# A change to a kernel

A Trainium2 kernel in raw Bass. Each change is traced through the code before it is run; then its result is given, and at the end why.

## The inputs

From the reference program:

~~~python
D_MODEL = 1024
BATCH = 1
SEQ = 256
DEPTH = 2
D_FF = 2816
FFN_HALF = 0.5
DN_HEAD_DIM = 128
DN_HEADS = D_MODEL // 128
DN_WIDTH = DN_HEADS * DN_HEAD_DIM
DN_CONV = 4
DN_CHUNK = 64
SB_HEAD_DIM = 128
SB_HEADS = D_MODEL // 128
SB_WIDTH = SB_HEADS * SB_HEAD_DIM
SB_BLOCK = 128
IN_SIZES = (3 * DN_WIDTH, DN_WIDTH, DN_HEADS, DN_HEADS, SB_WIDTH, SB_WIDTH, SB_WIDTH, D_MODEL, D_MODEL)
N_IN = 4 * DN_WIDTH + 2 * DN_HEADS + 3 * SB_WIDTH + 2 * D_MODEL
RMS_EPS = 1e-6
L2_EPS = 1e-6
GRID_W = 64
Q_BLOCK = 128
ROPE_THETA = 10000.0
EPS = 1e-6
MLA_HEADS = 6
MLA_NOPE = 64
MLA_ROPE = 32
MLA_V = 64
MLA_Q_RANK = 256
MLA_KV_RANK = 128
GQA_HEADS = 6
GQA_KV_HEADS = 2
GQA_DIM = 64
GMLP_GROUPS = 4
GMLP_DIM = 64
GMLP_CHUNK = 128
W_A = MLA_HEADS * MLA_V
W_B = GQA_HEADS * GQA_DIM
W_C = GMLP_GROUPS * GMLP_DIM
D_MIX = W_A + W_B + W_C
IN_SPLITS = (MLA_Q_RANK, MLA_KV_RANK, MLA_ROPE, W_B, GQA_KV_HEADS * GQA_DIM, GQA_KV_HEADS * GQA_DIM, 2 * W_C)
D_IN = 1568
MEM_HEADS = 4
def setup_inputs(seed=0):
    out = dict(first_inputs(seed))
    for name, value in second_inputs(seed + 1).items():
        if name != "x":
            out[name + "_2"] = value
    return out
def setup_inputs(seed=0):
    import zlib
    import numpy as np
    out = dict(_drawn_inputs(seed))
    spreads = {}
    factors = {'mla_q_norm_2': 3.368,
     'gqa_q_norm_2': 4.169,
     'gqa_k_norm_2': 4.681,
     'gmlp_v_norm_2': 3.744,
     'gmlp_b_s_2': 4.189,
     'mem_x_norm_2': 8.0,
     'mem_kv_norm_2': 8.0,
     'ffn_conv_b_2': 8.0}
    for name, (base, spread) in spreads.items():
        noise = np.random.default_rng([zlib.crc32(name.encode()), seed]).standard_normal(out[name].shape)
        drawn = base * np.exp(spread * noise) if base else spread * noise
        out[name] = __import__('jax').numpy.asarray(drawn.astype(out[name].dtype))
    for name, factor in factors.items():
        out[name] = (out[name] * factor).astype(out[name].dtype)
    return out
~~~

## The kernel

This version passes the check below. Parts that the changes do not touch are left out, as marked.

~~~python
from contextlib import ExitStack
from itertools import chain
import numpy as np
import concourse.bass as bass
from concourse import mybir
F32 = mybir.dt.float32
F32R = mybir.dt.float32r
ALU = mybir.AluOpType
ACT = mybir.ActivationFunctionType
AX_X = mybir.AxisListType.X
P = 128
D = 1024
S = 256
ST = S // P
KB = D // P
DFF = 2816
# ... lines 17 to 23 left out
HEADS = 8
H = P // 2
CHUNK = P
NPAIR = HEADS // 2
# ... lines 28 to 36 left out
MLA_DK, NOPE, ROPE = 96, 64, 32
MIX2_UNITS = 9 + 4 + 4 + 2 + 2
LAYER2_TURNS = (MIX2_UNITS + FFN_UNITS) // RING
V2_MIX, V2_CQ, V2_CKV, V2_GQ, V2_GK, V2_ON, V2_MEMX, V2_MEMKV, V2_FFN, V2_CB, V2_BS = 0, 8, 10, 11, 12, 13, 21, 29, 37, 45, 89
# ... lines 41 to 53 left out
def constants():
    c = np.zeros((P, CONST_TOTAL), np.float32)
    def put(name, value):
        at, w = CONST_AT[name]
# ... lines 58 to 71 left out
        later, earlier = (j, i) if n == 0 else (i, j)
        put(f"inv{n}", (-1.0 if n == 0 else 1.0) * ((j // (2 * s) == i // (2 * s)) & ((later // s) % 2 == 1) & ((earlier // s) % 2 == 0)).astype(np.float32).reshape(2, H, 2, H)[[0, 1], :, [0, 1]].reshape(P, H))
    before = (j < i).astype(np.float32)
# ... lines 75 to 77 left out
    def table(d_rot):
        t = np.arange(S, dtype=np.float32)
        row, col = np.floor(t / 64), t % 64
# ... lines 81 to 95 left out
class Steps:
    def __init__(self, names):
        self.names = list(names)
        assert len(set(self.names)) == len(self.names)
        self.count = len(self.names)
    def at(self, stage, name):
        return self.count * stage + (self.names.index(name) + 1)
class Own:
# ... lines 104 to 108 left out
    def link(self, ins):
        self.n += 1
        ins.then_inc(self.sem, 1)
        self.eng.wait_ge(self.sem, self.n)
LEVELS = 6
FRONT_PE = Steps(["rows", "keys", "gram", "scores", "values"])
FRONT_ACT = Steps(["silu", "norms", "down", "up"])
FRONT_DVE = Steps(["diff", "first", "xinv", "attn", "yinv"])
DELTA_PE = Steps(["turned"] + sum([[f"p{i}"] + (["eg"] if i == 2 else []) + [f"q{i}"] for i in range(LEVELS)], [])
                 + ["uw", "kv0", "ws1", "o", "osum"])
DELTA_ACT = Steps(["blocks", "uw", "query", "osq", "ors"])
DELTA_DVE = Steps(sum([[f"p{i}", f"y{i}"] + ([f"x{i}"] if i + 1 < LEVELS else []) for i in range(LEVELS)], [])
                  + ["qdec", "s0", "v1", "osq"])
PRE_ACT = Steps(["sq", "rs"])
SB_PE = Steps(["z", "tri", "pv"])
SB_ACT = Steps(["soft", "w", "o"])
SB_DVE = Steps(["nsp", "ex", "o"])
ROWS_ACT = Steps(["ln", "eg", "high"])
ROWS_DVE = Steps(["y", "g", "beg", "low", "cols"])
# ... lines 128 to 133 left out
M2_ACT = Steps(["sq", "gv", "rs", "wst", "gelu", "vrs", "qa", "kk", "kv", "e0"]
               + sum([[f"pt{b}"] + ([f"e{b + 1}"] if b + 1 < M2_BATCHES else []) + (["seg2", "seg0"] if b == M2_SEG_AFTER else [])
                      for b in range(M2_BATCHES)], []) + ["seg1"])
# ... lines 137 to 139 left out
ME_BATCHES = 2
ME_ORDER = [f"{kind}{b}" for kind in "stv" for b in range(ME_BATCHES)]
ME_PE = Steps(ME_ORDER)
ME_ACT = Steps([f"{kind}{b}" for kind in ("e", "pt", "oh") for b in range(ME_BATCHES)])
ME_DVE = Steps(["q0", "q1"] + [f"{kind}{b}" for kind in ("mx", "pn", "ol") for b in range(ME_BATCHES)])
# ... lines 145 to 149 left out
GATE_PAIR, UP_PAIR, SECOND_UP = 2, 0, 0
FIRST_SILU, SECOND_SILU = 7, 1
UNSCALED_AT = 4
# ... lines 153 to 161 stand in the diff
LAST = [("wb", c) for c in range(4)] + [("wo", c) for c in range(4)]
MIX1_ORDER = FIRST + sum(DELTA_BG, []) + sum(SB_BG, []) + LAST
MIX1_UNITS = len(MIX1_ORDER)
# ... lines 165 to 168 left out
FRONT_WEIGHT = [2, 2]
DELTA_WEIGHT = [2] + [1] * 12 + [1.3, 1, 1, 1.5, 2]
# ... lines 171 to 176 left out
DELTA_PLAN = sum((plan(numbers(units), (DELTA_WEIGHT if at else FRONT_WEIGHT + DELTA_WEIGHT)) for at, units in enumerate(DELTA_BG)), [])
# ... lines 178 to 184 left out
    kind, c = MIX1_ORDER[r]
# ... lines 186 to 195 left out
def build_program(nc, a, const, out):
    ctx = ExitStack()
    with ctx:
# ... lines 199 to 202 left out
        ps = ctx.enter_context(nc.psum_tensor("ps", [P, 8, 512], F32))
# ... lines 204 to 211 left out
        qT = sb("qT", [P, KB, S])
        kT = sb("kT", [P, KB, S])
        vT = sb("vT", [P, KB, S])
        zT = sb("zT", [P, KB, S])
        tok = sb("tok", [P, ST, D])
        sq = sb("sq", [P, 2, 512])
        rs = sb("rs", [P, 2, 512])
        decay, attn, yinv = (sb(n, [P, 512]) for n in ("decay", "attn", "yinv"))
        quad = sb("quad", [P, 4, 512])
        u_v, w_k, k_dec, q_dec = (quad[:, i, :] for i in range(4))
        levels = sb("levels", [P, 4, 512])
        xinv, plev, mlev, lmat = (levels[:, i, :] for i in range(4))
        whole = mlev
        x_half, p_half, y_half = (buf[:, 0:S] for buf in (xinv, plev, yinv))
# ... lines 226 to 230 left out
        vec2 = sb("vec2", [P, 3 * P])
        beta_r, g_r, eg_r = (sb(n, [HEADS, S]) for n in ("beta_r", "g_r", "eg_r"))
        select = sb("select", [P, HEADS], F32R)
        tcol = sb("tcol", [P, 4, ST, HEADS])
        norms = sb("norms", [P, 6, 4])
        hcol = sb("hcol", [HEADS, 4])
        gcol = sb("gcol", [P, 4])
# ... lines 238 to 240 left out
        row = sb("row", [P, S])
        negmax = sb("negmax", [P, 2, 4])
        psum_p = sb("psum_p", [P, 2, 4])
# ... lines 244 to 254 left out
        def cc(name):
            at, w = CONST_AT[name]
            return cst[:, at:at + w]
        def over(ap, n, axis=1):
            v = ap.unsqueeze(axis)
            shape = list(v.shape)
            shape[axis] = n
            return v.to_broadcast(shape)
# ... lines 263 to 266 left out
        roots = tok[:].rearrange("p t (k n) -> p (t k) n", n=S)
# ... lines 268 to 298 left out
        fr_pe, fr_act, fr_dve = sem("front_pe"), sem("front_act"), sem("front_dve")
# ... lines 300 to 324 left out
        def _(sp):
# ... lines 326 to 357 left out
            def rows(w, l, r0, n):
                return of_layer(w, l)[:, bass.ds(r0, n), :].rearrange("o (k p) n -> p (o k) n", p=P)
            def ffn(w_in, w_out, l, b, between=None):
                gate = lambda k, c, bb=0: load(b + bb, k, cols(w_in, l, 256 * c, 256), 8, 256)
                up = lambda k, c, bb=0: load(b + bb, k, cols(w_in, l, DFF + 256 * c, 256), 8, 256)
                down = lambda k, c, bb=0: load(b + bb, k, rows(w_out, l, 256 * c, 256), 2, D)
# ... lines 364 to 382 left out
            for l in range(DEPTH):
                b = LAYER1_TURNS * l
                ffn("ffn1_w_in", "ffn1_w_out", l, b, rest_of_constants if l == 0 else None)
                for r in range(MIX1_UNITS):
                    kind, _, c0, n = mix1_unit(r)
# ... lines 388 to 390 left out
            with sp.Fori(0, DEPTH) as l:
# ... lines 392 to 398 left out
                sp.dma_start(lmat[:, 0:S], of_layer("gmlp_v_norm_2", l).partition_broadcast(P).rearrange("p o n -> p (o n)")).then_inc(vec_loaded, 16)
# ... lines 400 to 439 left out
        def _(pool):
# ... lines 441 to 459 left out
        def _(pe):
# ... lines 461 to 473 left out
            def product(dst, pairs, first=True, last=True):
# ... lines 475 to 567 left out
            def ffn(f, b, gate_read, G0, next_n=None, last_up=None, vectors=None):
                F0 = NCH * f
                def up(bb, k, bank):
                    wide(bb, k, bank).then_inc(unit_done, 1)
                def down(bb, k, first, last):
# ... lines 573 to 575 left out
                    for at, (n, t) in enumerate(PIECE_ORDER):
# ... lines 577 to 580 left out
                        pairs = []
# ... lines 582 to 639 left out
            def unit1_parts(l, b, r):
                kind, c, _, n = mix1_unit(r)
# ... lines 642 to 664 left out
            def pre(l, c):
                pe.wait_ge(pre_act, PRE_ACT.at(NPAIR * l + c, "sq"))
# ... lines 667 to 669 left out
            def delta(l):
# ... lines 671 to 683 left out
                def front(c):
                    row_of(row_blocks[0], c, 4, fr_pe)
                    pe.wait_ge(fr_act, FRONT_ACT.at(NPAIR * l + c, "silu"))
                    for p in range(4):
                        ins = nc.tensor.transpose(blk(3, p), tile(kT, c, p), ident)
                    ins.then_inc(fr_pe, 1)
                    for p in range(4):
                        ins = mm(blk(2, p), tile(kT, c, p), tile(kT, c, p), start=True, stop=True)
                    ins.then_inc(fr_pe, 1)
                def scores(c):
                    for p in range(4):
                        ins = mm(blk(5, p), tile(kT, c, p), tile(qT, c, p), start=True, stop=True)
                    ins.then_inc(fr_pe, 1)
                def values(c):
                    pe.wait_ge(fr_dve, FRONT_DVE.at(NPAIR * l + c, "diff"))
                    for p in range(4):
                        ins = nc.tensor.transpose(blk(4, p), tile(vT, c, p), ident)
                    ins.then_inc(fr_pe, 1)
# ... lines 702 to 712 left out
                for c in range(NPAIR):
                    g = NPAIR * l + c
                    wa = lambda name: pe.wait_ge(dl_act, DELTA_ACT.at(g, name))
                    wv = lambda name: pe.wait_ge(dl_dve, DELTA_DVE.at(g, name))
                    wf = lambda name: pe.wait_ge(fr_dve, FRONT_DVE.at(g, name))
                    if c:
                        output_sums(c - 1)
                    wf("first")
                    for p, h in halves_of:
                        ins = mm(part(ps[:, 2, :], p, h), part(p_half, p, h), cc("half")[ROWS[h], :], start=True, stop=True)
                    ins.then_inc(dl_pe, 1)
                    yield
                    for i in range(LEVELS):
                        if i:
                            wv(f"y{i - 1}")
                        else:
                            wf("yinv")
# ... lines 730 to 792 left out
            def stick(l, c):
                g = NPAIR * l + c
                wa = lambda name: pe.wait_ge(sb_act, SB_ACT.at(g, name))
                wv = lambda name: pe.wait_ge(sb_dve, SB_DVE.at(g, name))
# ... lines 797 to 825 left out
            def with_units(steps, todo, parts):
                unit = None
                for at, _ in enumerate(steps):
                    for r, part in todo[at] if at < len(todo) else ():
                        if part == 0:
                            unit = parts(r)
                        next(unit)
# ... lines 833 to 902 left out
            def mixer2(l, b, q):
                wa = lambda name: pe.wait_ge(m2_act, M2_ACT.at(l, name))
                wv = lambda name: pe.wait_ge(m2_dve, M2_DVE.at(l, name))
# ... lines 906 to 926 left out
                product(ps[:, 1, S:2 * S], [(col(w, c, P, P), hb(c)) for c in range(KB)]).then_inc(unit_done, 1)
                pe.wait_ge(h_ready, 4 * q + 8)
                turn_row(3 * l + 3 * DEPTH, MIX2_ROW)
                for u in (2, 3):
                    arrived(b, u)
                    w = weights(u, 4, 384)
                    for j in range(3):
                        pairs = []
# ... lines 935 to 953 left out
                mm(ps[:, 3, :], cc("halves"), flat(kT[:, 5:7, :]), start=True, stop=True).then_inc(m2_pe, 1)
# ... lines 955 to 964 left out
                mm(ps[:, 3, :], cc("rot"), flat(qT[:, 2:4, :]), start=True, stop=True).then_inc(m2_pe, 1)
# ... lines 966 to 1015 left out
                def attention():
# ... lines 1017 to 1087 left out
            def memory(l, b, q):
                wa = lambda name: pe.wait_ge(me_act, ME_ACT.at(l, name))
                wv = lambda name: pe.wait_ge(me_dve, ME_DVE.at(l, name))
# ... lines 1091 to 1146 left out
        def _(act):
# ... lines 1148 to 1150 left out
            def split(b, k, width=UNIT):
# ... lines 1152 to 1154 left out
                fn(hi[:, slot, 0:width], raw[:, slot, 0:width], ACT.Copy).then_inc(hi_ready, 1)
# ... lines 1156 to 1184 left out
            def take_row(e, bank):
                act.wait_ge(row_turned, e + 1)
                fn(row[:], ps[:, bank, 0:S], ACT.Copy).then_inc(row_ready, 1)
# ... lines 1188 to 1195 left out
            def ffn(f, b, bank_of_first=0):
                F0 = NCH * f
                def silu(j, src=halves(GATE_PAIR)):
# ... lines 1199 to 1213 left out
            def evac1(l, r):
                kind, c, _, n = mix1_unit(r)
# ... lines 1216 to 1231 left out
                fn(dst, v, ACT.Copy).then_inc(bank_free[bank], 1)
# ... lines 1233 to 1236 left out
            def silu_pair(l, c):
# ... lines 1238 to 1242 left out
                ins.then_inc(fr_act, 1)
                act.preload_act_table_set(LOGS)
            def pre_squares(l, c):
# ... lines 1246 to 1249 left out
                fn(levels[:, 1, :].rearrange("p (k n) -> p k n", n=S), kT[:, sl, :], ACT.Square).then_inc(pre_act, 1)
# ... lines 1251 to 1253 left out
            def delta(l):
                two = lambda v: v.rearrange("p (k n) -> p k n", n=S)
                sums, root, inverse = (norms[:, i, :] for i in range(3))
                def key_norms(c):
                    act.wait_ge(fr_pe, FRONT_PE.at(NPAIR * l + c, "keys"))
                    for p in range(4):
                        of = slice(p * P, (p + 1) * P)
                        ins = fn(xinv[:, of], ps[:, 3, of], ACT.Square, accum_out=norms[:, 0, p:p + 1])
                    own.link(ins)
                    own.link(fn(sums, sums, ACT.Ln, bias=eps_t[:, 0:1]))
                    fn(root, sums, ACT.Exp, scale=-0.5)
                    fn(inverse, sums, ACT.Exp, scale=-1.0).then_inc(fr_act, 1)
                def decays(c):
                    act.wait_ge(fr_dve, FRONT_DVE.at(NPAIR * l + c, "diff"))
                    fn(lmat[:], lmat[:], ACT.Exp, scale=-1.0).then_inc(fr_act, 1)
                    fn(decay[:], decay[:], ACT.Exp).then_inc(fr_act, 1)
                def output_roots(c):
                    act.wait_ge(dl_pe, DELTA_PE.at(NPAIR * l + c, "osum"))
# ... lines 1272 to 1279 stand in the diff
                    sl = slice(2 * c, 2 * c + 2)
                    wp = lambda name: act.wait_ge(dl_pe, DELTA_PE.at(g, name))
                    wv = lambda name: act.wait_ge(dl_dve, DELTA_DVE.at(g, name))
                    if c:
                        output_roots(c - 1)
                    for _ in range(1 + 2 * (LEVELS - 1)):
                        yield
                    wv(f"y{LEVELS - 2}")
# ... lines 1288 to 1295 left out
                    fn(w_k[:], ps[:, 5, :], ACT.Copy).then_inc(dl_act, 1)
                    wv("qdec")
                    fn(ps[:, 6:8, S:2 * S], qT[:, sl, :], ACT.Square, scale=QUERY_EPS).then_inc(dl_act, 1)
# ... lines 1299 to 1305 left out
                        key_norms(c + 1)
                    yield
                    if c + 1 < NPAIR:
                        decays(c + 1)
                    wp("o")
                    fn(two(sq[:, 0, :]), ps[:, 6:8, 0:S], ACT.Square).then_inc(dl_act, 1)
                    if c + 1 == NPAIR:
                        pre_roots(l, 0)
                    yield
                    if c + 1 == NPAIR:
                        output_roots(c)
                    yield
            def stick(l, c):
                g = NPAIR * l + c
                wp = lambda name: act.wait_ge(sb_pe, SB_PE.at(g, name))
                wv = lambda name: act.wait_ge(sb_dve, SB_DVE.at(g, name))
# ... lines 1322 to 1330 left out
                fn(soft, soft, ACT.Ln, bias=1.0).then_inc(sb_act, 1)
# ... lines 1332 to 1346 left out
                if c == 0:
                    act.wait_ge(unit_done, RING * b_of(l) + (MIX1_ORDER.index(("sk", 3)) + RING + 1))
                fn(hT_h[:, sl, :], ps[:, 6, :].rearrange("p (k n) -> p k n", n=S), ACT.Copy).then_inc(sb_act, 1)
                yield
            def with_units(steps, todo, b, evac, split=split):
                late = []
                at = 0
                while True:
                    for r in late:
                        evac(r)
                    late = []
                    if next(steps, "end") == "end":
                        break
                    for r, part in todo[at] if at < len(todo) else ():
                        if part == 0:
                            if r - 2 in late:
                                late.remove(r - 2)
                                evac(r - 2)
                            split(b, r + 2)
                        if part == PARTS - 1:
                            late.append(r)
                    at += 1
# ... lines 1369 to 1373 left out
            def mixer1(l, b, gain):
# ... lines 1375 to 1385 left out
                for g in range(4):
                    act.wait_ge(exact_ready, 4 * l + (g + 1))
                    sl = slice(2 * g, 2 * g + 2)
                    fn(hT_h[:, sl, :], exact[:, sl, :], ACT.Copy).then_inc(exact_high, 1)
# ... lines 1390 to 1398 left out
                fn(beta_r[:, :], ps[0:HEADS, B_AT % 2, 0:S], ACT.Exp, scale=-1.0).then_inc(bank_free[B_AT % 2], 1)
# ... lines 1400 to 1406 left out
                fn(e, e, ACT.Ln, bias=1.0).then_inc(rows_act, 1)
# ... lines 1408 to 1473 left out
            def mixer2(l, b, q):
                wp = lambda name: act.wait_ge(m2_pe, M2_PE.at(l, name))
                wv = lambda name: act.wait_ge(m2_dve, M2_DVE.at(l, name))
                sig = lambda ins: ins.then_inc(m2_act, 1)
                two = lambda v: v.rearrange("p (k n) -> p k n", n=S)
                scaled = lambda i: act.wait_ge(unit_scaled, 3 * l + i)
# ... lines 1480 to 1533 left out
                def mem_out(r):
# ... lines 1535 to 1537 left out
                    fn(dst, two(ps[:, 7 - m, :]), ACT.Copy).then_inc(mem_kv, 1)
                segs = ((0, 384), (384, 768), (768, D))
                spare = levels[:].rearrange("p (t k) n -> p t (k n)", t=ST)
                def segment(i):
# ... lines 1542 to 1545 left out
                    own.link(fn(rstd[:, 2 * i:2 * i + 2], ss[:, 2 * i:2 * i + 2], ACT.Ln, bias=e1, scale=1.0 / (c1 - c0)))
                    sig(fn(rstd[:, 2 * i:2 * i + 2], rstd[:, 2 * i:2 * i + 2], ACT.Exp, scale=-0.5))
                def early(beta):
                    if beta == M2_SEG_AFTER:
                        wv(f"o{beta - 1}")
                        segment(2)
                        segment(0)
                def out_highs(i0, i1):
# ... lines 1554 to 1566 stand in the diff
                    if kind == "s":
                        wv(f"mx{beta}")
# ... lines 1569 to 1575 stand in the diff
                        sig(fn(pts[w], ps[:, bank[w]:bank[w] + 2, :].rearrange("p b (k n) -> p (b k) n", n=S), ACT.Copy))
                        if beta == M2_BATCHES - 1:
                            last()
                    else:
                        after(beta)
                    yield
            def memory(l, b, n, q):
                wp = lambda name: act.wait_ge(me_pe, ME_PE.at(l, name))
                wv = lambda name: act.wait_ge(me_dve, ME_DVE.at(l, name))
                sig = lambda ins: ins.then_inc(me_act, 1)
                two = lambda v: v.rearrange("p (k n) -> p k n", n=S)
# ... lines 1587 to 1589 left out
                for g in range(1, 3):
                    high_pair(q + 3, g, gain2(V2_MEMX), o_h, MEMORY_BANKS[g])
                enter(3 * l + (3 * DEPTH + 1), n, q + 3, gain2(V2_MEMX), MEMORY_BANKS, MEMORY_ROW, 3, lambda i: split(b, 19 + i), o_h)
# ... lines 1593 to 1599 stand in the diff
                def silu(j, dst):
                    act.wait_ge(gate_used, G0 + j + 1)
                    act.wait_ge(act_ready, F0 + j + 1)
                    fn(dst, decay[:].rearrange("p (k n) -> p k n", n=S), ACT.Silu).then_inc(sil_ready, 1)
                silu(0, in_one(FIRST_SILU))
                split(b, 4)
                split(b, 5)
                silu(1, in_one(SECOND_SILU))
# ... lines 1608 to 1657 left out
            fn(result[:, 1, 0:D // 2], result[:, 1, 0:D // 2], ACT.Copy, scale=rstd[:, 1:2]).then_inc(last_half, 1)
# ... lines 1659 to 1661 left out
        def _(dve):
            own = Own(dve, dve_own)
            V = nc.vector
            tt, stt, ts = V.tensor_tensor, V.scalar_tensor_tensor, V.tensor_scalar
# ... lines 1666 to 1684 left out
            def columns(n, dst, tiles, bank=7):
                dve.wait_ge(vec_taken, n + 1)
                V.tensor_copy(dst, ps[:, bank, 0:tiles * P]).then_inc(vec_ready, 1)
# ... lines 1688 to 1703 left out
            def ffn(f, b, e, bank_of_first=0, lows=None, take_vectors=None, scale_memory=None):
                F0 = NCH * f
                def chunk(bb, kg, ku, kd, j, parts=act_parts, one_gate=None, one_up=None):
                    gate, up = one_gate or halves(GATE_PAIR), one_up or halves(UP_PAIR)
# ... lines 1708 to 1718 left out
                    halve(h, l_, up).then_inc(act_ready, 1)
# ... lines 1720 to 1732 left out
            def evac1(l, b, r, blocks=(0, 1)):
                kind, c, _, n = mix1_unit(r)
# ... lines 1735 to 1755 left out
                elif kind == "wa":
                    dve.wait_ge(gates_ready, l + 1)
                    tt(zT[:, sl, :], zT[:, sl, :], src, ALU.mult).then_inc(bank_free[bank], 1)
# ... lines 1759 to 1769 left out
            def pre_norm(l, c):
                dve.wait_ge(pre_act, PRE_ACT.at(NPAIR * l + c, "rs"))
                q, k = qT[:, 2 * c:2 * c + 2, :], kT[:, 2 * c:2 * c + 2, :]
                rq, rk = (ps[:, 2 + i, :].rearrange("p (k n) -> p k n", n=S) for i in range(2))
                stt(out=q, in0=q, scalar=gcol[:, 0:1], in1=rq, op0=ALU.mult, op1=ALU.mult)
                stt(out=k, in0=k, scalar=vec1[:, V1_SBK:V1_SBK + 1], in1=rk, op0=ALU.mult, op1=ALU.mult).then_inc(pre_dve, 1)
            def delta(l):
                four = lambda v: v.rearrange("p (k n) -> p k n", n=P)
# ... lines 1778 to 1785 stand in the diff
                    return column(kind, c).unsqueeze(3).to_broadcast([P, 2, ST, P])
                def differences(c):
                    dve.wait_ge(fr_pe, FRONT_PE.at(NPAIR * l + c, "rows"))
                    own.link(tt(tiles(decay[:]), tiles(ps[:, 4, :]), along(1, c), ALU.subtract))
                    ts(lmat[:], decay[:], 0.0, None, ALU.max)
# ... lines 1791 to 1807 stand in the diff
                    dve.wait_ge(fr_act, FRONT_ACT.at(NPAIR * l + c, "up"))
                    dve.wait_ge(fr_pe, FRONT_PE.at(NPAIR * l + c, "scores"))
                    tt(attn[:], decay[:], ps[:, 5, :], ALU.mult).then_inc(fr_dve, 1)
                def outputs(c):
# ... lines 1812 to 1814 left out
                    own.link(stt(out=t1, in0=t1, scalar=vec1[:, V1_ON:V1_ON + 1], in1=two(rs[:, 0, :]), op0=ALU.mult, op1=ALU.mult))
# ... lines 1816 to 1824 left out
                for c in range(NPAIR):
                    g = NPAIR * l + c
                    sl = slice(2 * c, 2 * c + 2)
                    wp = lambda name: dve.wait_ge(dl_pe, DELTA_PE.at(g, name))
                    wa = lambda name: dve.wait_ge(dl_act, DELTA_ACT.at(g, name))
                    wp("turned")
                    tt(compact(y_half), over(cc("half"), 4), compact(ps[:, 2, 0:S]), ALU.add).then_inc(fr_dve, 1)
                    yield
                    for i in range(LEVELS):
                        wp(f"p{i}")
                        if i + 1 < LEVELS:
                            tt(compact(p_half), compact(ps[:, 2, 0:S]), over(cc(f"inv{i + 1}"), 4), ALU.mult).then_inc(dl_dve, 1)
                        else:
                            V.tensor_copy(p_half[0:H, :], ps[0:H, 2, 0:S]).then_inc(dl_dve, 1)
                        if i == 0 and c:
                            outputs(c - 1)
                        elif i == 1 and c:
# ... lines 1842 to 1850 stand in the diff
                        wp(f"q{i}")
                        if i + 1 < LEVELS:
                            tt(y_half, y_half, ps[:, 2, 0:S], ALU.subtract).then_inc(dl_dve, 1)
                            tt(x_half, x_half, ps[:, 5, 0:S], ALU.subtract).then_inc(dl_dve, 1)
                        else:
                            ts(four(whole[0:H, :])[:, :, H:P], compact(ps[0:H, 2, 0:S]), -1.0, None, ALU.mult).then_inc(dl_dve, 1)
                        yield
                    wp("eg")
                    tt(two(q_dec[:]), qT[:, sl, :], two(ps[:, 6, :]), ALU.mult).then_inc(dl_dve, 1)
# ... lines 1860 to 1862 left out
                    V.tensor_copy(state[:, :, :], ps[:, 4, 0:S].rearrange("p (i n) -> p i n", i=2)).then_inc(dl_dve, 1)
# ... lines 1864 to 1883 left out
            def stick(l, c):
                g = NPAIR * l + c
                wp = lambda name: dve.wait_ge(sb_pe, SB_PE.at(g, name))
                wa = lambda name: dve.wait_ge(sb_act, SB_ACT.at(g, name))
                sl = slice(2 * c, 2 * c + 2)
                two = lambda v: v.rearrange("p (k n) -> p k n", n=S)
# ... lines 1890 to 1893 left out
                tt(pair(neg), pair(neg), over(cc("sbneg"), 2), ALU.mult).then_inc(sb_dve, 1)
                yield
                wp("tri")
                stt(out=pair(soft), in0=ps[:, 4:6, 0:384], scalar=0.0, in1=over(cc("sbadd"), 2), op0=ALU.min, op1=ALU.add).then_inc(sb_dve, 1)
# ... lines 1898 to 1901 left out
                tt(hT_l[:, sl, :], two(ps[:, 6, :]), hT_h[:, sl, :].bitcast(F32), ALU.subtract).then_inc(sb_dve, 1)
                yield
            def with_units(steps, todo, l, b, late):
                for at, _ in enumerate(steps):
                    if late:
                        evac1(l, b, *late.pop(0))
                    for r, part in todo[at] if at < len(todo) else ():
                        while part == 0 and late and late[0][0] <= r - 2:
                            evac1(l, b, *late.pop(0))
                        if part == PARTS - 1:
                            late += [(r, (0,)), (r, (1,))] if mix1_unit(r)[0] in ("q", "k", "v") else [(r,)]
                while late:
                    evac1(l, b, *late.pop(0))
            def mixer1(l, b):
# ... lines 1916 to 1936 left out
                ts(y, ps[h8, A_AT % 2, 0:S], hcol[:, 0:1], None, ALU.add).then_inc(rows_dve, 1)
# ... lines 1938 to 1954 left out
                    ins = tt(part[ROW_LOW:ROW_LOW + HEADS], r_[:, :], part[0:HEADS].bitcast(F32), ALU.subtract)
                ins.then_inc(rows_dve, 1)
# ... lines 1957 to 1963 stand in the diff
                for r in range(MIX1_UNITS - len(LAST), MIX1_UNITS):
                    evac1(l, b, r)
# ... lines 1966 to 1968 left out
            V.memset(whole, 0.0).then_inc(zeros_ready, 1)
            V.memset(stage[:], 0.0).then_inc(zeroed, 1)
            V.memset(eps_t[:, 1:2], EPS * P * EPS)
            V.memset(eps_t[:, 0:1], EPS).then_inc(eps_ready, 1)
# ... lines 1973 to 1988 left out
            def scale_memory(l):
                for t in range(ST):
                    dve.wait_ge(mem_rstd, ST * l + (t + 1))
                    ts(memx[:, t, :], memx[:, t, :], rstd[:, 6 + t:7 + t], None, ALU.mult).then_inc(xn_ready, 1)
# ... lines 1993 to 1996 left out
            for l in range(DEPTH):
# ... lines 1998 to 2000 left out
                if l == 0:
                    dve.wait_ge(gain_turned, 1)
                    V.tensor_copy(gain_first[:, :], ps[:, 1, 0:KB]).then_inc(gain_ready, 1)
# ... lines 2004 to 2031 left out
            def mixer2(l, b, q):
                wp = lambda name: dve.wait_ge(m2_pe, M2_PE.at(l, name))
                wa = lambda name: dve.wait_ge(m2_act, M2_ACT.at(l, name))
                me = lambda name: dve.wait_ge(m2_dve, M2_DVE.at(l, name))
# ... lines 2036 to 2041 stand in the diff
                for u in (0, 1, 3):
                    dve.wait_ge(unit_done, RING * b + (u + RING + 1))
                    if u == 3:
                        ins = tt(ps[:, 2:5, 0:S], ps[:, 2:5, 0:S], over(row[:], 3), ALU.mult)
# ... lines 2046 to 2050 left out
                keys, cosk, sink = (v.rearrange("p (t n) -> p t n", t=ST) for v in (decay[:, 0:ST * GV], cc("cosk"), cc("sink")))
# ... lines 2052 to 2054 left out
                own.link(tt(key_rope[:, :, 64:96], keys, cosk, ALU.mult))
                sig(tt(key_rope[:, :, 64:96], key_rope[:, :, 64:96], swapped, ALU.add))
                wp("kturn")
# ... lines 2058 to 2067 stand in the diff
                wp("rope")
                me("gn")
                wa("vrs")
                turned_g = (attn, mlev)
                for i in range(2):
                    ins = tt(two(turned_g[i]), two(ps[:, 2 + i, :]), over(cc("sinb"), 2), ALU.mult)
                sig(ins)
# ... lines 2075 to 2090 left out
                def mixed():
# ... lines 2092 to 2096 left out
                    for t in range(ST):
                        for g in range(4):
                            c = slice(t * S + 64 * g, t * S + 64 * g + 64)
                            ins = stt(out=tok[:, t, 768 + 64 * g:832 + 64 * g], in0=ps[:, 6, c], scalar=v2(V2_BS + g), in1=xinv[:, c], op0=ALU.add, op1=ALU.mult)
                    sig(ins)
                def seg(i, t):
# ... lines 2103 to 2109 stand in the diff
                    if beta + 1 < M2_BATCHES:
                        top(beta + 1)
                    if beta == M2_SEG_AFTER + 1:
# ... lines 2113 to 2133 left out
                for m in range(4):
                    dve.wait_ge(unit_done, RING * b + (13 + m + RING + 1))
                    c = slice(S * m, S * (m + 1))
                    src = ps[:, 4 + m % 2, :].rearrange("p (t n) -> p t n", n=S)
# ... lines 2138 to 2148 stand in the diff
                sig = lambda ins: ins.then_inc(me_dve, 1)
                low_pair(q + 3, 3, gain2(V2_MEMX), o_h, o_l, MEMORY_BANKS[3])
                dve.wait_ge(row_ready, 3 * l + (3 * DEPTH + 2))
# ... lines 2152 to 2160 stand in the diff
                    own.link(V.reciprocal(rinv[:, beta, :], psum_p[:, beta, :]))
                    for i in range(2 * ST):
                        ins = ts(pbuf[:, i * S:(i + 1) * S], pbuf[:, i * S:(i + 1) * S], rinv[:, beta, i:i + 1], None, ALU.mult)
                    sig(ins)
# ... lines 2165 to 2179 left out
            def conv_ffn(l, b):
# ... lines 2181 to 2198 left out
                def chunk(bb, kg, ku, kd, j, parts=act_parts, one_gate=None, one_up=None, silu=ps[:, UP_PAIR:UP_PAIR + 2, S:2 * S]):
                    gate, up = one_gate or halves(GATE_PAIR), one_up or halves(UP_PAIR)
# ... lines 2201 to 2207 left out
                    convolve(mlev, up, 2 * j + FB).then_inc(up_used, 1)
# ... lines 2209 to 2214 left out
                    halve(h, l_, up).then_inc(act_ready, 1)
# ... lines 2216 to 2254 left out
        return nc.dram_tensor(name, value.shape, _mybir.dt.from_np(value.dtype), kind="ExternalInput").ap()
# ... lines 2256 to 2262 left out
~~~

## The check

Each version is built for the chip and then run in the instruction-level simulator with its race detector on. The run must end, and the outputs must be finite and agree with the reference within bounds. A version can fail by a data race, a semaphore race, a deadlock, NaN or inf, wrong values, a read of memory that it has not written, or a refusal by the build. The simulator fills memory that was never written with NaN and refuses most reads of bytes that still belong to an earlier tile. The race detector takes semaphore waits and drains, with what follows from them, as order. Queue order serves between TensorE's matmuls and transposes, except in the row-tile case below; on another engine it does not order a compute instruction's write after an earlier compute instruction's read, whatever the distance. It also counts as data races, when nothing orders them, two engines on one PSUM bank and 32-partition quadrant, reads included; two matmuls from different row tiles of one tiling mode into one bank and quadrant; and two Pool instructions in which different Q7 cores both read or both write the same 16 partitions, the cores being counted from each operand's start partition. A wait on an engine's compute instruction covers its earlier compute instructions. Most reads of SBUF or PSUM bytes last written under another tensor's name are refused, padding included.

## Change 1, to the kernel above

~~~diff
--- before.py
+++ after.py
@@ -153,9 +153,9 @@
 PIECE_ORDER = [(n, t) for n in range(2) for t in range(ST)]
 def pair_units(c):
     return [(kind, c) for kind in ("q", "k", "v", "z")]
-FIRST = [("sv", 0), ("sv", 1), ("q", 0), ("z", 0), ("b", 0), ("k", 0), ("a", 0), ("v", 0), ("q", 1)]
+FIRST = [("sv", 0), ("sv", 1), ("q", 0), ("z", 0), ("b", 0), ("k", 0), ("a", 0), ("v", 0), ("sv", 2)]
 B_AT, A_AT = FIRST.index(("b", 0)), FIRST.index(("a", 0))
-DELTA_BG = [pair_units(1)[1:] + [("sv", 2), ("sv", 3), ("gb", 0)], pair_units(2) + [("sq", 0), ("sk", 0)],
+DELTA_BG = [pair_units(1) + [("sv", 3), ("gb", 0)], pair_units(2) + [("sq", 0), ("sk", 0)],
             pair_units(3) + [("sq", 1), ("sk", 1), ("ga", 0)],
             [("sq", 2), ("sk", 2), ("ga", 1), ("ga", 2), ("gb", 1), ("gb", 2)]]
 SB_BG = [[("ga", 3), ("gb", 3), ("gb", 3.5), ("sq", 3), ("sk", 3)], [("wa", c) for c in range(4)]]
@@ -1272,8 +1272,8 @@
                     own.link(fn(two(rs[:, 0, :]), ps[:, 6:8, S:2 * S], ACT.Ln, bias=eps_t[:, 1:2], scale=1.0 / P))
                     fn(rs[:, 0, :], rs[:, 0, :], ACT.Exp, scale=-0.5).then_inc(dl_act, 1)
                 key_norms(0)
+                decays(0)
                 yield
-                decays(0)
                 yield
                 for c in range(NPAIR):
                     g = NPAIR * l + c
@@ -1554,13 +1554,13 @@
                     for i in range(i0, i1):
                         high_pair(q + 2, i, gain_out, hT_h, i, OUT_AT)
                 order = scores_order(M2_BATCHES)
-                softmaxes = attention([order[0], order[2], order[1]] + order[3:], wp, wv, sig, lambda n: (MLA_DK if n < 3 else 64) ** -0.5,
+                softmaxes = attention([order[0], order[2], order[1]] + order[3:], wp, wv, sig,
                                       (qT[:, 4:8, :], zT[:, 0:4, :]), (4, 4), early, lambda: out_highs(0, 2))
                 with_units(chain((None,), softmaxes), MEM_PLAN, b, mem_out)
                 wv(f"o{M2_BATCHES - 1}")
                 segment(1)
                 out_highs(2, 4)
-            def attention(order, wp, wv, sig, scale, pts, bank, after, last=None):
+            def attention(order, wp, wv, sig, pts, bank, after, last=None):
                 for step in order:
                     kind, beta = step[0], int(step[1:])
                     w = beta % 2
@@ -1569,7 +1569,7 @@
                         pbuf = (sqf, rsf)[w]
                         for i in range(2 * ST):
                             ins = fn(pbuf[:, i * S:(i + 1) * S], ps[:, 2 * w + i // ST, (i % ST) * S:(i % ST + 1) * S], ACT.Exp,
-                                     bias=negmax[:, w, i:i + 1], scale=scale(beta), accum_out=psum_p[:, w, i:i + 1])
+                                     bias=negmax[:, w, i:i + 1], accum_out=psum_p[:, w, i:i + 1])
                         sig(ins)
                     elif kind == "t":
                         wp(step)
@@ -1593,7 +1593,7 @@
                 def out_high(beta):
                     wp(f"v{beta}")
                     sig(fn(o_h[:, 2 * beta:2 * beta + 2, :], two(ps[:, 2 * beta, :]), ACT.Copy))
-                for _ in attention(ME_ORDER, wp, wv, sig, lambda n: P ** -0.5, (kT[:, 4:8, :], zT[:, 0:4, :]), (4, 6), out_high):
+                for _ in attention(ME_ORDER, wp, wv, sig, (kT[:, 4:8, :], zT[:, 0:4, :]), (4, 6), out_high):
                     pass
             def conv_ffn(l, b):
                 F0, G0 = NCH * l + 2 * NCH * DEPTH, NCH * l
@@ -1778,8 +1778,6 @@
                 two = lambda v: v.rearrange("p (k n) -> p k n", n=S)
                 tiles = lambda v: v.rearrange("p (i t n) -> p i t n", i=2, t=ST)
                 compact = lambda v: v.rearrange("p (k n) -> p k n", n=H)
-                pairs = lambda v: v.rearrange("p (i t) -> p i t", i=2)
-                per_key = lambda i: norms[:, i, :].unsqueeze(2).to_broadcast([P, 4, P])
                 def column(kind, c):
                     return tcol[:, kind, :, 2 * c:2 * c + 2].rearrange("p t i -> p i t")
                 def along(kind, c):
@@ -1791,17 +1789,23 @@
                     ts(decay[:], decay[:], 0.0, None, ALU.min).then_inc(fr_dve, 1)
                 def lower(c):
                     wf = lambda name: dve.wait_ge(fr_act, FRONT_ACT.at(NPAIR * l + c, name))
+                    dve.wait_ge(fr_pe, FRONT_PE.at(NPAIR * l + c, "gram"))
+                    own.link(tt(tiles(ps[:, 2, :]), tiles(ps[:, 2, :]), along(0, c), ALU.mult))
                     wf("norms")
-                    tt(pairs(norms[:, 3, :]), column(0, c), pairs(norms[:, 1, :]), ALU.mult)
-                    tt(pairs(norms[:, 4, :]), column(0, c), pairs(norms[:, 2, :]), ALU.mult)
-                    own.link(tt(pairs(norms[:, 5, :]), column(2, c), pairs(norms[:, 2, :]), ALU.mult))
-                    dve.wait_ge(fr_pe, FRONT_PE.at(NPAIR * l + c, "gram"))
-                    own.link(tt(four(ps[:, 2, :]), four(ps[:, 2, :]), per_key(4), ALU.mult))
                     wf("down")
-                    own.link(tt(lmat[:], lmat[:], ps[:, 2, :], ALU.mult))
+                    for p in range(4):
+                        n = slice(p * P, (p + 1) * P)
+                        ins = stt(out=ps[:, 2, n], in0=ps[:, 2, n], scalar=norms[:, 2, p:p + 1], in1=lmat[:, n], op0=ALU.mult, op1=ALU.mult)
+                    own.link(ins)
                     for h, rows in enumerate(ROWS):
-                        ins = tt(compact(p_half)[rows], four(lmat[rows, :])[:, :, h * H:(h + 1) * H], over(cc("inv0")[rows], 4), ALU.mult)
-                    ins.then_inc(fr_dve, 1)
+                        tt(compact(p_half)[rows], four(ps[rows, 2, :])[:, :, h * H:(h + 1) * H], over(cc("inv0")[rows], 4), ALU.mult)
+                    V.tensor_copy(lmat[:], ps[:, 2, :]).then_inc(fr_dve, 1)
+                def scaled(dst, bank, c, kind, root):
+                    for p, (i, t) in enumerate((i, t) for i in range(2) for t in range(ST)):
+                        n = slice(p * P, (p + 1) * P)
+                        ins = stt(out=dst[:, n], in0=ps[:, bank, n], scalar=tcol[:, kind, t, 2 * c + i:2 * c + i + 1],
+                                  in1=norms[:, root, p:p + 1].to_broadcast([P, P]), op0=ALU.mult, op1=ALU.mult)
+                    return ins
                 def started(c):
                     dve.wait_ge(fr_dve, FRONT_DVE.at(NPAIR * l + c, "first"))
                     tt(compact(x_half), compact(p_half), over(cc("half"), 4), ALU.add).then_inc(fr_dve, 1)
@@ -1842,9 +1846,9 @@
                             stored(c - 1)
                         elif i == 2:
                             dve.wait_ge(fr_pe, FRONT_PE.at(g, "values"))
-                            tt(four(u_v[:]), four(ps[:, 4, :]), per_key(3), ALU.mult)
+                            scaled(u_v, 4, c, 0, 1)
                         elif i == 3:
-                            tt(four(w_k[:]), four(ps[:, 3, :]), per_key(5), ALU.mult)
+                            scaled(w_k, 3, c, 2, 2)
                         elif i == 4:
                             tt(tiles(k_dec[:]), tiles(ps[:, 3, :]), along(3, c), ALU.mult)
                         yield
@@ -1957,7 +1961,7 @@
                 dve.wait_ge(rows_pe, l + 1)
                 V.tensor_copy(tcol[:].rearrange("p a t h -> p (a t h)"), ps[:, 7, 0:4 * ST * HEADS]).then_inc(rows_dve, 1)
                 dve.wait_ge(rows_dve, ROWS_DVE.at(l, "cols"))
-                with_units(delta(l), DELTA_PLAN, l, b, [(8, (0, 1))])
+                with_units(delta(l), DELTA_PLAN, l, b, [])
                 with_units(chain(*(stick(l, c) for c in range(NPAIR))), SB_PLAN, l, b, [])
                 q = 3 * l + 2
                 lows = lambda g: low_pair(q, g, lambda k: vec1[:, V1_FFN2 + k:V1_FFN2 + k + 1], hT_h, hT_l, TURN_BANKS[g])
@@ -2036,6 +2040,8 @@
                 sig = lambda ins: ins.then_inc(m2_dve, 1)
                 v2 = lambda c: vec2[:, c:c + 1]
                 two = lambda v: v.rearrange("p (k n) -> p k n", n=S)
+                ts(gcol[:, 1:3], vec2[:, V2_CQ:V2_CQ + 2], float(MLA_DK) ** -0.5, None, ALU.mult)
+                own.link(ts(gcol[:, 3:4], v2(V2_GQ), 64 ** -0.5, None, ALU.mult))
                 for g in range(4):
                     low_pair(q + 1, g, gain2(V2_MEMKV), o_h, o_l, MEMX_BANKS[g])
                 dve.wait_ge(row_ready, 3 * l + (3 * DEPTH + 1))
@@ -2058,10 +2064,10 @@
                 sig(V.tensor_copy(vT[r, 0:6, :], over(ps[r, 4, 0:S], 6)))
                 wa("rs")
                 for j in range(4):
-                    ins = stt(out=qT[:, j, :], in0=qT[:, j, :], scalar=v2(V2_GK if j == 3 else V2_GQ), in1=roots[:, 2 + j, :], op0=ALU.mult, op1=ALU.mult)
+                    ins = stt(out=qT[:, j, :], in0=qT[:, j, :], scalar=v2(V2_GK) if j == 3 else gcol[:, 3:4], in1=roots[:, 2 + j, :], op0=ALU.mult, op1=ALU.mult)
                 sig(ins)
                 for k in range(3):
-                    ins = stt(out=zT[:, k, :], in0=zT[:, k, :], scalar=v2(V2_CQ + k), in1=roots[:, (0, 0, 1)[k], :], op0=ALU.mult, op1=ALU.mult)
+                    ins = stt(out=zT[:, k, :], in0=zT[:, k, :], scalar=v2(V2_CKV) if k == 2 else gcol[:, 1 + k:2 + k], in1=roots[:, (0, 0, 1)[k], :], op0=ALU.mult, op1=ALU.mult)
                 own.link(ins)
                 dve.wait_ge(unit_done, RING * b + (6 + RING + 1))
                 sig(halve(cn_h, cn_l, zT[:, 0:3, :]))
@@ -2103,7 +2109,7 @@
                     c0, c1 = ((0, 384), (384, 768), (768, D))[i]
                     return ts(tok[:, t, c0:c1], tok[:, t, c0:c1], rstd[:, 2 * i + t:2 * i + t + 1], None, ALU.mult)
                 def top(beta):
-                    maxima(beta, wp, sig, MLA_DK if beta < 3 else 64)
+                    maxima(beta, wp, sig)
                 top(0)
                 mixed()
                 for beta in range(M2_BATCHES):
@@ -2138,11 +2144,10 @@
                     tt(x[:, :, c], x[:, :, c], src, ALU.add).then_inc(x_ready, 1)
                     if m >= 1:
                         low_pair(q + 3, m - 1, gain2(V2_MEMX), o_h, o_l, MEMORY_BANKS[m - 1])
-            def maxima(beta, wp, sig, dk):
+            def maxima(beta, wp, sig):
                 wp(f"s{beta}")
                 w = beta % 2
-                own.link(V.tensor_reduce(negmax[:, w, :], ps[:, 2 * w:2 * w + 2, :].rearrange("p b (t n) -> p (b t) n", n=S), AX_X, ALU.max))
-                sig(ts(negmax[:, w, :], negmax[:, w, :], -float(dk) ** -0.5, None, ALU.mult))
+                sig(V.tensor_reduce(negmax[:, w, :], ps[:, 2 * w:2 * w + 2, :].rearrange("p b (t n) -> p (b t) n", n=S), AX_X, ALU.max, negate=True))
             def memory(l, b, n, q):
                 wp = lambda name: dve.wait_ge(me_pe, ME_PE.at(l, name))
                 wa = lambda name: dve.wait_ge(me_act, ME_ACT.at(l, name))
@@ -2152,9 +2157,9 @@
                 for m in range(2):
                     dve.wait_ge(unit_done, RING * b + (17 + m + RING + 1))
                     two = lambda v: v.rearrange("p (k n) -> p k n", n=S)
-                    sig(tt(qT[:, 2 * m:2 * m + 2, :], two(ps[:, 6 + m, :]), over(row[:], 2), ALU.mult))
+                    sig(stt(out=qT[:, 2 * m:2 * m + 2, :], in0=two(ps[:, 6 + m, :]), scalar=P ** -0.5, in1=over(row[:], 2), op0=ALU.mult, op1=ALU.mult))
                 for beta in range(ME_BATCHES):
-                    maxima(beta, wp, sig, P)
+                    maxima(beta, wp, sig)
                 for beta in range(ME_BATCHES):
                     pbuf = (sqf, rsf)[beta]
                     wa(f"e{beta}")
~~~

### Trace

1. Hunks in order.
   - `FIRST`: slot 8 becomes `("sv", 2)`. `DELTA_BG[0]` becomes q1, k1, v1, z1, sv3, gb0.
   - ACT `delta`: `decays(0)` moves ahead of the first yield.
   - ACT `attention`: the `scale` argument goes; Exp runs at scale 1 with bias `negmax`.
   - DVE `delta`: `pairs` and `per_key` go.
   - DVE `lower`: works in PSUM bank 2, with `stt` per block, then copies to `lmat`.
   - DVE `scaled`: new, writes `u_v` and `w_k` from banks 4 and 3 using `norms[:, 1]` and `norms[:, 2]`.
   - DVE `mixer1`: the initial late list is empty.
   - DVE `mixer2`: writes `gcol[:, 1:4]` and uses it as the gains.
   - `maxima`: one negated reduce.
   - `memory`: `stt` with scalar `P ** -0.5`.

2. Unit numbering. The old group 0 held 3+3 = 6 units, the new one 4+2 = 6. `FIRST` keeps 9 entries, so `MIX1_UNITS` is unchanged. B_AT = 4 and A_AT = 6 still lie before slot 8. Load, PE and evacuation all index `MIX1_ORDER`, so they move together. q1 is now r = 9 in the background plan. Group 1 already places q, k, v, z in its first four of six positions; group 0 has 4 more weight in front. Its share 4/6 × 24.8 = 16.5 is 12.5 into the delta part, against 13.9 in group 1, so pair 1 is ready no later, relatively, than pair 2.

3. Who frees the bank of r = 8 now? DVE formerly carried `(8, (0, 1))` because q goes through its convolution. sv units at r = 0 and 1 already stand in `FIRST`, and ACT's `evac1` ends with `fn(dst, v, ACT.Copy).then_inc(bank_free[bank], 1)`. The kind tests and the `FIRST` loop are left out, so neither the evacuator of sv2 nor its destination's earlier users can be confirmed. No printed line shows unit 8 dropped.

4. `decays(0)` now blocks ACT on "diff" earlier. Can "diff" depend on a later ACT step? `differences(0)` waits only on PE "rows". `key_norms(0)` has just waited for "keys", the second PE front signal, so "rows" has already fired. ACT increments remain norms, down, up, matching `FRONT_ACT`. DVE's call order in lines 1816-1824 is not printed; `differences` itself asks ACT for nothing.

5. `lower`, values. Formerly bank 2 was multiplied by column(0)·inverse and by `lmat`. Now column(0) goes in through `along(0, c)`, then `norms[:, 2, p]` and `lmat[:, n]`. Block p = 2i+t matches the old "(i t)" view. The product is the same up to rounding.

6. `lower`, order. The first `tt` waits for "gram" and is linked. The four `stt` read that result in place; "norms" and "down" are waited on before them. `own.link(ins)` on the last covers all four, so the `tt` into `p_half` and the `tensor_copy` writing `lmat` follow both the bank 2 writes and the `lmat` reads. The copy carries "first", and a wait on it covers the `p_half` writes. PE's next bank 2 write stands behind `wf("first")`, and `started` also waits for "first" before reading `p_half`. Reading bank 2 up to the copy therefore meets no PE write.

7. Legality: each `stt` has one PSUM tensor and one SBUF tensor; the scalar is a [P, 1] fp32 column. The Trainium skill's PSUM page limits a VectorE instruction to one PSUM tensor input and does not count pointer scalars, and writes here are fp32. Both conditions hold, in `scaled` too, whose broadcast in1 lies in SBUF at partition 0.

8. `scaled` reads `norms[:, 1]` and `[:, 2]` at levels 2 and 3, where snapshots in rows 3 to 5 served before. Can `key_norms(c + 1)` overwrite them first? On ACT it comes after `wv("qdec")`. DVE signals "qdec" after the six levels, so that wait covers the reads at i = 2 and 3. For c = 0 the values were awaited in `lower(0)`; for c = 3 there is no next call. The last trip for l is followed by the next layer's `key_norms(0)` far behind the same kind of wait. Closed by `wv("qdec")`.

9. `scaled` values: `u_v` takes column 0 with root 1, the old row 3. `w_k` takes column 2 with inverse 2, the old row 5. Indices `tcol[:, kind, t, 2c+i]` agree with `column`. Bank 4 has the "values" wait still; both results are written before y2 and y3 are signalled, as before.

10. Attention scale. Batches 0-2 use MLA_DK = 96: zT 0 and 1 carry the query rank and take the scaled gain; k = 2 takes V2_CKV = 10 = V2_CQ+2 unscaled. The later up-projection and rotation are linear. GQA blocks j = 0..2 take 64^-0.5, the key j = 3 does not. Memory queries take 128^-0.5. Softmax becomes exp(s' − max s'), the same value.

11. `gcol[:, 1:4]`: width 4 fits. The linked second `ts` covers the first before any read. `pre_norm` uses only column 0. Other uses in omitted lines are not visible. Stage 2 rows start at 3·DEPTH, after all of stage 1, so the layers' columns do not alternate.

12. The new `ts` reads `vec2` on DVE at the top of `mixer2`, ahead of `low_pair` and its waits. `columns` writes such vectors on DVE. The skill's VectorE page says its pipeline drain does not make a same-engine read-after-write safe, so a wait or an explicit drain is needed. The `take_vectors` call sits inside `ffn`. The exact call place is left out, so this is a risk rather than a finding.

13. `maxima` drops its own link. The reduce writes `negmax` once, so no dependent second operation remains; ACT waits for "mx". `wp(f"s{beta}")` precedes it and covers DVE work feeding those scores. One increment of the stage semaphore per call remains, matching `M2_DVE` and `ME_DVE`. In `mixed`, seg 2 relies on ACT's rstd, which comes after `wv(f"o{beta - 1}")`. The `negate=True` keyword is unseen elsewhere; the Trainium skill does not say.

14. Weighing. Every printed hazard is closed. The riskiest new access is the late read of `norms` in `scaled`, closed by `wv("qdec")`. Left over are the unseen evacuation of sv2 and the early `vec2` read, the latter a possible data race. The forecast is a pass.

Verdict before the run: it passes the check (chance of passing: 72 in 100).

### Result

The version passed the check.

## Why change 1 passed

A near version failed with a data race:

~~~text
PsumBankConflict: PSUM bank conflict (core 0): Activation READ(ps) and the earlier DVE READ(ps) both use PSUM bank 2, partitions 0-31, and nothing orders them: the earlier instruction is DVE instruction #188 and engine Activation is only synchronized with DVE instructions through #187.
Prior Instruction I-17570 : DVE TensorTensor wait:S[front_dve]>=2 out=[dt.float32@sb_levels_set+512:[[2048, 64], [1, 256]]] in=[dt.float32@ps_set+1024:[[4096, 64], [128, 4], [1, 64]], dt.float32@sb_const_set+832:[[3392, 64], [0, 4], [1, 64]]] op=AluOpType.mult 
[cut]
~~~

From that version to this one (the hunks that bear on the fault; 9 others are left out):

~~~diff
--- before.py
+++ after.py
@@ -113,6 +113,6 @@
 LEVELS = 6
 FRONT_PE = Steps(["rows", "keys", "gram", "scores", "values"])
-FRONT_ACT = Steps(["silu", "norms", "down", "up", "lower"])
-FRONT_DVE = Steps(["diff", "product", "first", "xinv", "attn", "yinv"])
+FRONT_ACT = Steps(["silu", "norms", "down", "up"])
+FRONT_DVE = Steps(["diff", "first", "xinv", "attn", "yinv"])
 DELTA_PE = Steps(["turned"] + sum([[f"p{i}"] + (["eg"] if i == 2 else []) + [f"q{i}"] for i in range(LEVELS)], [])
                  + ["uw", "kv0", "ws1", "o", "osum"])
@@ -719,5 +719,4 @@
                         output_sums(c - 1)
                     wf("first")
-                    pe.wait_ge(fr_act, FRONT_ACT.at(g, "lower"))
                     for p, h in halves_of:
                         ins = mm(part(ps[:, 2, :], p, h), part(p_half, p, h), cc("half")[ROWS[h], :], start=True, stop=True)
@@ -1269,7 +1268,4 @@
                     fn(lmat[:], lmat[:], ACT.Exp, scale=-1.0).then_inc(fr_act, 1)
                     fn(decay[:], decay[:], ACT.Exp).then_inc(fr_act, 1)
-                def lower_copied(c):
-                    act.wait_ge(fr_dve, FRONT_DVE.at(NPAIR * l + c, "product"))
-                    fn(lmat[:], ps[:, 2, :], ACT.Copy).then_inc(fr_act, 1)
                 def output_roots(c):
                     act.wait_ge(dl_pe, DELTA_PE.at(NPAIR * l + c, "osum"))
@@ -1277,7 +1273,6 @@
                     fn(rs[:, 0, :], rs[:, 0, :], ACT.Exp, scale=-0.5).then_inc(dl_act, 1)
                 key_norms(0)
+                decays(0)
                 yield
-                decays(0)
-                lower_copied(0)
                 yield
                 for c in range(NPAIR):
@@ -1315,7 +1310,5 @@
                     wp("o")
                     fn(two(sq[:, 0, :]), ps[:, 6:8, 0:S], ACT.Square).then_inc(dl_act, 1)
-                    if c + 1 < NPAIR:
-                        lower_copied(c + 1)
-                    else:
+                    if c + 1 == NPAIR:
                         pre_roots(l, 0)
                     yield
@@ -1804,9 +1797,8 @@
                         n = slice(p * P, (p + 1) * P)
                         ins = stt(out=ps[:, 2, n], in0=ps[:, 2, n], scalar=norms[:, 2, p:p + 1], in1=lmat[:, n], op0=ALU.mult, op1=ALU.mult)
-                    ins.then_inc(fr_dve, 1)
-                    dve.wait_ge(fr_dve, FRONT_DVE.at(NPAIR * l + c, "product"))
+                    own.link(ins)
                     for h, rows in enumerate(ROWS):
-                        ins = tt(compact(p_half)[rows], four(ps[rows, 2, :])[:, :, h * H:(h + 1) * H], over(cc("inv0")[rows], 4), ALU.mult)
-                    ins.then_inc(fr_dve, 1)
+                        tt(compact(p_half)[rows], four(ps[rows, 2, :])[:, :, h * H:(h + 1) * H], over(cc("inv0")[rows], 4), ALU.mult)
+                    V.tensor_copy(lmat[:], ps[:, 2, :]).then_inc(fr_dve, 1)
                 def scaled(dst, bank, c, kind, root):
                     for p, (i, t) in enumerate((i, t) for i in range(2) for t in range(ST)):
~~~

The bank-2 handling in `lower` is the place most easily broken. After the four `stt` write bank 2, it has two readers: the `tt` pair that writes `p_half`, and the copy that refreshes `lmat`. Here both run on DVE: `own.link(ins)` orders the `stt` writes before both, and `V.tensor_copy(lmat[:], ps[:, 2, :]).then_inc(fr_dve, 1)` comes last. PE's next write to bank 2 stands behind `wf("first")`, and a wait on the copy covers the earlier `tt`.

In the near version the copy was on ACT: `fn(lmat[:], ps[:, 2, :], ACT.Copy)` after a wait for "product". DVE waited for the same value (`S[front_dve]>=2`; "product" is the second step) and then read bank 2 itself. The message names DVE instruction #188, a TensorTensor reading `ps_set+1024` (2 × 512, bank 2) on 64 partitions, while ACT is synchronized only through #187. The ACT reader is likely that Copy; the message does not print it.

The rule is in the message and in the skill's PSUM page alike: two engines on one bank and quadrant conflict, reads against reads included. "product" ordered both readers after the writes, but not against each other.

On a chip. No chip run of this version is shown, and a pass in the simulator leaves that open.

The trace in hindsight. The forecast was right. Step 6 decided it: it follows the link, the `tt` reads, the copy and `wf("first")`. It tests bank 2 only against PE ("meets no PE write") and does not name ACT as a possible second reader, the case the near version ran into. Step 14 puts the riskiest access in `scaled`; `wv("qdec")` does close that one.

Step 13 is false in "In `mixed`, seg 2 relies": the printed lines of `mixed` hold no `seg`. `seg` is a separate function defined after it, and its calls are left out, likely under `if beta == M2_SEG_AFTER + 1:`.

Steps 3, 11 and 12 rested partly on left-out lines. The pass settles, for the checker, the evacuation of sv2, the early `vec2` read and `negate=True`.

To carry over. When a copy out of a PSUM bank is added or moved between engines, list every other reader of that bank and quadrant as well as the writers. One shared "written" signal does not keep two reading engines apart.
